# A change to a kernel

A Trainium2 kernel in raw Bass. Each change is traced through the code before it is run; then its result is given, and at the end why.

## The inputs

From the reference program:

~~~python
D_MODEL = 1024
BATCH = 1
SEQ = 512
DEPTH = 1
D_CONV = 1024
CONV_WIDTH = 31
RWKV_HEAD = 64
RWKV_HEADS = D_MODEL // RWKV_HEAD
D_RWKV = RWKV_HEADS * RWKV_HEAD
DECAY_LORA = 64
AAA_LORA = 64
TS_WIDTH = 3 * D_RWKV + DECAY_LORA + AAA_LORA
SPLITS = (D_CONV, 2 * D_CONV, 3 * D_CONV, 3 * D_CONV + TS_WIDTH, 3 * D_CONV + TS_WIDTH + D_RWKV, 3 * D_CONV + TS_WIDTH + D_RWKV + D_MODEL)
D_IN = 3 * D_CONV + TS_WIDTH + D_RWKV + 2 * D_MODEL
RWKV_SPLITS = (D_RWKV, 2 * D_RWKV, 3 * D_RWKV, 3 * D_RWKV + DECAY_LORA)
RMS_EPS = 1e-6
LN_EPS = 1e-5
GN_EPS = 64e-5
L2_EPS = 1e-12
DEPTH_2 = 2
CHUNK = 64
N_META = 16
Q_BLOCK = 128
N_A = max(1, DEPTH_2 // 2)
N_B = DEPTH_2 - N_A
N_HEADS = 8
A_HEAD_DIM = D_MODEL // N_HEADS
A_KV_HEADS = 2
IDX_HEADS = 8
IDX_DIM = 64
TOPK_MAX = 256
A_Q = N_HEADS * A_HEAD_DIM
A_KV = A_KV_HEADS * A_HEAD_DIM
A_IDXQ = IDX_HEADS * IDX_DIM
A_IN = A_Q + 2 * A_KV + A_IDXQ + IDX_DIM + IDX_HEADS
B_HEAD_DIM = D_MODEL // (2 * N_HEADS)
def setup_inputs(seed=0):
    out = dict(first_inputs(seed))
    for name, value in second_inputs(seed + 1).items():
        if name != "x":
            out[name + "_2"] = value
    return out
def setup_inputs(seed=0):
    import zlib
    import numpy as np
    out = dict(_drawn_inputs(seed))
    spreads = {}
    factors = {'ada_b': 3.27,
     'conv_b': 7.898,
     'conv_ln_b': 8.0,
     'rwkv_w2': 7.831,
     'rwkv_a0': 3.773,
     'rwkv_gn_b': 7.48,
     'qn_a_2': 5.697,
     'kn_a_2': 5.196,
     'lam_q1_2': 4.857,
     'lam_k1_2': 4.694,
     'lam_q2_2': 6.633,
     'conv_b_2': 4.414,
     'kn_b_2': 3.287,
     'qn_b_2': 3.739,
     'subln_b_2': 2.695}
    for name, (base, spread) in spreads.items():
        noise = np.random.default_rng([zlib.crc32(name.encode()), seed]).standard_normal(out[name].shape)
        drawn = base * np.exp(spread * noise) if base else spread * noise
        out[name] = __import__('jax').numpy.asarray(drawn.astype(out[name].dtype))
    for name, factor in factors.items():
        out[name] = (out[name] * factor).astype(out[name].dtype)
    return out
~~~

## The kernel

This version passes the check below. Parts that the changes do not touch are left out, as marked.

~~~python
from contextlib import ExitStack
from itertools import chain
import math
import numpy as np
import concourse.bass as bass
from concourse import mybir
F32 = mybir.dt.float32
F32R = mybir.dt.float32r
ALU = mybir.AluOpType
ACT = mybir.ActivationFunctionType
P = 128
S = 512
T = 528
HT = 264
LATE = 516
# ... lines 16 to 40 left out
    at = 0
# ... lines 42 to 53 left out
CI, CONE, CBLK, CPAIR, CLEV = 0, 128, 256, 384, 512
# ... lines 55 to 116 left out
SIGNALS = {
    "sums": "x_sum mod_sum table mean_sum var_sum stats_sum meta_sum res_a_sum ffn0_sum res_b_sum",
# ... lines 119 to 123 left out
    "b_sums": "lam_sum kb_sum vb_turned qb_sum ob_sum",
# ... lines 125 to 136 left out
    "act_b": "lam_exp kb_sq kb_log kb_rs Vb qb_sq qb_log qb_rs",
    "act_b_maps": "b_exp b_scaled b_PT_act b_o ob_sq ob_log ob_rs ob_hi",
    "lo_dve": "lo_dve gate_half ada_dve",
    "dve_start": "x_squares x_normed mod_half mod_part mod gsb gs hg h u",
    "dve_pair": "A R K To tap conv cols shift_zero low mix cs dd kk_max dd_gap cs_mid kk k_mod b_raw B rk "
                "Tt Mt To_first bv X XT Rp Ph gn_mean gn_g gn_b os",
    "dve_out": "y mm conv_add conv_sum mean conv_centred conv_sq conv_normed conv_gated y2 gated mixed m x2",
    "dve_norm": "n0 x3_squares stats_0 stats_1 stats_meta",
    "dve_a": "ki_raw wi qi score ka_raw round above equal ranks picked ka va qa_raw qa",
# ... lines 146 to 153 stand in the diff
}
SIGNAL_OF = {step: name for name, steps in SIGNALS.items() for step in steps.split()}
class Tally:
# ... lines 157 to 161 left out
    def up(self, step, *key):
        name = SIGNAL_OF[step]
        n = self.n[name] = self.n.get(name, 0) + 1
        assert not self.known or self.value[(step, *key)] == n, (step, key)
        assert self.known or (step, *key) not in self.value, (step, key)
        self.value[(step, *key)] = n
        return self.sems[name], 1
    def at(self, step, *key):
        assert not self.known or (step, *key) in self.value, (step, key)
        return self.sems[SIGNAL_OF[step]], self.value.get((step, *key), 1)
# ... lines 172 to 174 left out
    def wait_ge(self, sem, value):
        if self.seen.get(id(sem), 0) < value:
            self.seen[id(sem)] = value
            self.engine.wait_ge(sem, value)
# ... lines 179 to 181 left out
def build(nc, wall, xT, vecs, consts, onehot, relt, lora, metaT, outT, gdram, odram):
    ctx = ExitStack()
    with ctx:
        tally = Tally(lambda name: ctx.enter_context(nc.semaphore("s_" + name)))
# ... lines 186 to 194 stand in the diff
        s_raw = [ctx.enter_context(nc.semaphore(f"s_raw{i}")) for i in range(NRAW)]
        s_ada = [ctx.enter_context(nc.semaphore(f"s_ada{i}")) for i in range(16)]
        s_c, s_con, s_x, s_xb, s_tab, s_gd, s_lora, s_od, s_res, s_meta, s_tz, s_out = (
            ctx.enter_context(nc.semaphore(n)) for n in
            ("s_c", "s_con", "s_x", "s_xb", "s_tab", "s_gd", "s_lora", "s_od", "s_res", "s_meta", "s_tz", "s_out"))
        s_ol = [ctx.enter_context(nc.semaphore(n)) for n in ("s_ol0", "s_ol1")]
        cur = [0]
        def keep(name, cols, dt=F32, parts=P):
            t = sb(name, cur[0], cols, dt, parts)
            cur[0] += (cols * 4 + 31) // 32 * 32
            return t
        raw = [keep(f"raw{i}", SLOT) for i in range(NRAW)]
        whi = [keep(f"whi{i}", SLOT, F32R) for i in range(NSPL)]
        wlo = [keep(f"wlo{i}", SLOT, F32R) for i in range(NSPL)]
        vec = keep("vec", NV)
        con = keep("con", NC)
# ... lines 211 to 216 stand in the diff
        def col_of(name, j, n):
            return vec[:, VEC[name] + j:VEC[name] + j + n]
        def cst(first, n=128, parts=P):
            return con[0:parts, first:first + n]
        epscol = {x: con[:, CEPS + n:CEPS + n + 1] for n, x in enumerate(EPS)}
        ident, ones, blk = cst(CI), cst(CONE), cst(CBLK)
        omu, ka1, kk256 = own[:, 0:25], own[:, 25:33], own[:, 33:41]
        hhi = grid(sb("hhi", top, 8 * S, F32R), 8)
        hlo = grid(sb("hlo", top + 16384, 8 * S, F32R), 8)
        u = grid(sb("u", top + 32768, 8 * 542), 8)
        uv = u[:, :, 30:542]
        z1 = top + 32768 + 8 * 542 * 4
        xt = grid(sb("xt", z1, 8 * S), 8)
        sq0 = grid(sb("sq", z1 + 16384, 2 * S), 2)
        acc0 = sb("acc", z1 + 20480, S)
        rstd0 = sb("rstd", z1 + 22528, S)
        hg = grid(sb("hg", z1 + 24576, 2 * S), 2)
        sg = grid(sb("sg", z1 + 28672, 2 * S), 2)
        macc = sb("macc", z1 + 32768, S)
        oh = sb("oh", z1 + 40960, NG, F32, 32)
        rt = sb("rt", z1 + 40960 + NG * 4, 8, F32, 32)
        gsb = sb("gsb", z1 + 40960 + NG * 4 + 32, NG, F32, 8)
        shelf = [top + SLOT * 4 * n for n in range(8)], [z1 + 47104 + SLOT * 4 * n for n in range(8)]
        group_bank = (2, 7, 3, 6, 4, 5)
        early = [sb(f"early{g}{kp}", shelf[g % 2][4 * (g // 2) + kp], SLOT) for g, kp in EARLY]
        sc = small[:, 0:8]
        gs = small[:, 8:16]
        ca = [sb("ca0", z1, S), sb("ca1", z1 + 2048, S)]
        m = [z1 + 4096]
        def tmp(name, cols, parts=P):
            t = sb(name, m[0], cols, F32, parts)
            m[0] += cols * 4
# ... lines 249 to 301 left out
        x2 = grid(sb("x2", z1 + 20480, 8 * S), 8)
        assert HOFF - 2 * 8 * T * 4 >= z1 + 53248
        sq3, acc3 = grid(sb("sq_f", z1 + 44672, 2 * S), 2), grid(sb("acc_f", z1 + 48768, 2 * S), 2)
        rstd3 = sb("rstd_f", z1 + 52864, S)
        sqm = grid(sb("sqm", z1 + 54912, 128), 8)
        NOFF = HOFF - 2 * 8 * T * 4
        m = [top]
        def blockmem(name, cols, dt=F32, parts=P):
            t = sb(name, m[0], cols, dt, parts)
            m[0] += (cols * 4 + 31) // 32 * 32
            assert m[0] <= NOFF, name
            return t
        nhi, nlo = grid(sb("nhi", NOFF, 8 * T, F32R), 8), grid(sb("nlo", NOFF + 8 * T * 4, 8 * T, F32R), 8)
        sq = grid(blockmem("sq3", 2 * T), 2)
        acc, rstd = blockmem("acc3", 536), blockmem("rstd3", 536)
# ... lines 317 to 320 left out
        olo_a = grid(sb("olo_a", m[0], 8 * T, F32R), 8)
# ... lines 322 to 337 left out
        ohi_a = grid(sb("ohi_a", m[0] - 9 * T * 4, 8 * T, F32R), 8)
        sqh, vTb = acc, sq
# ... lines 340 to 349 left out
        olo_b = grid(sb("olo_b", m[0], 8 * T, F32R), 8)
        kB = grid(blockmem("kB", 8 * T), 8)
        Vb = grid(blockmem("Vb", 5 * 1024), 5)
        ohi_b = grid(sb("ohi_b", m[0], 8 * T, F32R), 8)
        qB = grid(blockmem("qB", 8 * T), 8)
        Lb = grid(blockmem("Lb", 6 * T), 6)
        PTb = [grid(blockmem("PTb", 5 * P), 5)]
# ... lines 357 to 362 stand in the diff
                return [(PS[:, b, 0:n], first, n)]
            return [(PS[:, b + p, 0:n // 2], first + p * n // 2, n // 2) for p in range(2)]
        def psv(n, b):
            return PS[:, b, 0:n] if n <= 512 else PS[:, b:b + 2, 0:n // 2]
# ... lines 367 to 370 left out
        def late_rows(i):
            return rows_of(i, T - LATE)
# ... lines 373 to 425 left out
        def tensor(e):
# ... lines 427 to 465 left out
            def x_sum():
                on.wait_ge(s_con, 16)
                on.wait_ge(*at("x_squares", 7))
                e.matmul(PS[:, 1, :], ones, acc0[:, :], start=True, stop=True).then_inc(*up("x_sum"))
# ... lines 470 to 513 left out
            def prep(j):
# ... lines 515 to 523 left out
                e.matmul(PS[:, b, :], blk, tB[:, :], start=True, stop=True).then_inc(*up("kk_sum", j))
# ... lines 525 to 528 left out
            def core(j):
# ... lines 530 to 593 left out
                e.matmul(PS[:, b, :], blk, rr[j % 2][:, :], start=True, stop=True).then_inc(*up("bonus", j))
# ... lines 595 to 640 left out
            def side(j):
# ... lines 642 to 658 left out
                e.matmul(PS[:, b, :], blk, oc[:, :], start=True, stop=True).then_inc(*up("oc_sum", j))
# ... lines 660 to 662 left out
                e.matmul(PS[:, b, :], blk, sqo[:, :], start=True, stop=True).then_inc(*up("gn_sum", j))
# ... lines 664 to 673 left out
            for j in range(8):
# ... lines 675 to 680 left out
                full("rwkv_out", yhi, ylo, halves(S, b), y_ready if j == 0 else None)
                if j == 5:
                    on.wait_ge(*at("oc", 7))
                    on.wait_ge(*at("conv_sum"))
                    e.matmul(PS[:, 6, :], ones, acc2[:, :], start=True, stop=True).then_inc(*up("mean_sum"))
            for j in range(8):
# ... lines 687 to 689 left out
                full("w_in", hhi, hlo, halves(S, b))
                if j == 2:
                    on.wait_ge(*at("conv_sq", 7))
                    e.matmul(PS[:, 7, :], ones, acc1[:, :], start=True, stop=True).then_inc(*up("var_sum"))
            for j in range(8):
                b = j % 4
                on.wait_ge(*(at("gsig", j + 4) if j < 4 else at("gated", j - 4)))
                full("conv_out", yhi, ylo, halves(S, b), (lambda k: on.wait_ge(*at("y2", k))) if j == 0 else None)
            for j in range(8):
                b = j % 4
                on.wait_ge(*(at("gated", j + 4) if j < 4 else at("x2", j - 4)))
                full("out", mhi, mlo, halves(S, b), (lambda k: on.wait_ge(*at("m", k))) if j == 0 else None)
# ... lines 702 to 723 left out
                while later:
                    later.pop(0)()
            def sums(src, n, b, mat):
# ... lines 727 to 732 stand in the diff
                flush()
                return b
# ... lines 735 to 743 stand in the diff
                    on.wait_ge(*at(name + "_squares", 7))
                    bank_free(6, (name + "_log",))
                    sums(acc, n, 6, ones).then_inc(*up(name + "_sum"))
                later.append(rest)
            def first_stats():
                on.wait_ge(*at("x3_squares", 7))
                bank_free(6, ("stats_log",), ("stats_1",))
                e.matmul(PS[:, 6, :], ones, acc3[:, 0, :], start=True, stop=True)
                e.matmul(PS[:, 7, :], ones, acc3[:, 1, :], start=True, stop=True).then_inc(*up("stats_sum"))
                on.wait_ge(*at("meta_sq"))
                bank_free(4, ("stats_meta",))
                for k in range(8):
                    q = e.matmul(PS[:, 5, 0:16], ones, sqm[:, k, :], start=(k == 0), stop=(k == 7))
                q.then_inc(*up("meta_sum"))
            later.append(first_stats)
            def steps_of(what, b, hi_, lo_, rhs=None, k0=0, n=T):
                for k, _ in enumerate(product(what, hi_, lo_, halves(n, b, T - n), rhs, k0=k0)):
# ... lines 761 to 770 left out
            def made_a():
# ... lines 772 to 785 left out
                for name, n in (("ka", 2), ("va", 2), ("qa", 8)):
                    for k in range(n):
                        b = banks[name, k] = pair_of_banks(("Vk", k) if name == "va" else (name + "_log", k))
                        yield from steps_of("a_in", b, nhi, nlo)
                        def norm(name=name, k=k, b=b):
# ... lines 791 to 793 left out
                            else:
                                on.wait_ge(*at(name + "_sq", k))
                                sums(sqh, T, b, ones).then_inc(*up(name + "_sum", k))
# ... lines 797 to 825 left out
            def attend_a():
# ... lines 827 to 842 left out
                def turn(n):
                    h, i = steps[n]
                    q0, nq, w = rows_of(i)
                    L = La[:, n % 3, :]
# ... lines 847 to 880 left out
            def residual(what, name, hi_, lo_, rhs, n, n_units=1, first=0):
                for j in range(8):
                    b = pair_of_banks((name, j))
                    for c in range(n_units):
                        full(what, hi_, lo_, halves(n, b, T - n), (lambda k: on.wait_ge(*at(rhs, k))) if j == 0 else None,
# ... lines 886 to 888 left out
            def ffn(layer, rhs):
                for j in range(22):
                    for n in range(2):
                        normed(f"up{layer}", ("U", layer, j, n), (lambda k: on.wait_ge(*at(rhs, k))) if j == n == 0 else None,
                               (T, LATE)[layer])
                residual(f"down{layer}", f"ffn{layer}", fhi[layer], flo[layer], f"f{layer}", (T, S)[layer], 3)
            residual("a_out", "res_a", ohi_a, olo_a, "oa", T, first=6)
            ffn(0, "res_a_n")
            on.wait_ge(*at("lam_pr"))
            bank_free(4, ("lam_exp",))
# ... lines 899 to 912 stand in the diff
                    yield from steps_of("b_kv", b, nhi, nlo)
                    def turn_vb(h=h, b=b):
                        on.wait_ge(*at("vb", h))
                        turn_v(vTb[:, h % 2, :], b).then_inc(*up("vb_turned", h))
                    later.append(turn_vb)
                    yield
                for j in range(8):
                    b = pair_of_banks(("res_b1", j))
                    yield from steps_of("b_out", b, ohi_b, olo_b, (lambda k: on.wait_ge(*at("ob", k))) if j == 0 else None, n=LATE)
                    yield
            def attend():
# ... lines 924 to 931 left out
                def scores(n, maps):
                    h, i = steps[n]
                    q0, nq, w = late_rows(i)
                    on.wait_ge(*at("qb", h))
                    on.wait_ge(*at("kb", h))
                    wide = w > 512
                    for s in maps:
                        scores_free((4, 5) if wide else (4 + s,), ("b_max", n, s))
                    m_ = HT if wide else 136 if w > 144 else min(w, 72)
                    for lo in range(0, w, m_):
                        hi_ = min(lo + m_, w)
                        for s in maps:
                            out = PS[0:nq, 4 + lo // HT, 0:HT] if wide else PS[0:nq, 4 + s, lo:hi_]
                            q = e.matmul(out, qB[rowsof[s], h, q0:q0 + nq], kB[rowsof[s], h, lo:hi_], start=True, stop=True)
                            if hi_ == w:
                                q.then_inc(*up("b_scores", n, s))
                def turn(n):
                    h, i = steps[n]
                    q0, nq, w = late_rows(i)
                    L = Lb[:, 2 * (n % 3), :]
                    whole, rem = w // P, w % P
                    b, c0 = rest_at(w)
                    on.wait_ge(*at("b_weights", n))
# ... lines 955 to 977 left out
                for n in range(N + 6):
# ... lines 979 to 985 left out
                    if wide:
                        scores(n, (1,))
                    yield
                    if 2 <= n <= N + 1:
# ... lines 990 to 998 stand in the diff
            residual("b_out", "res_b", ohi_b, olo_b, "ob", LATE, first=4)
            ffn(1, "res_b_n")
            flush()
            assert count.next == NU
        def scalar(e):
# ... lines 1004 to 1010 left out
            def act(out, src, func, **kw):
                if func in (ACT.Ln, ACT.Exp):
                    log_exp()
                elif func in (ACT.Sigmoid, ACT.Silu, ACT.Tanh):
                    table[0] = func
                return e.activation(out, src, func, **kw)
# ... lines 1017 to 1031 left out
            def power(dst, n, b, scale, eps, log, rsqrt):
                log_exp()
                dst = dst[:, T - n:T] if n > S else dst[:, 0:n]
                act(sv(dst, n), psv(n, b), ACT.Ln, scale=scale, bias=epscol[eps]).then_inc(*up(*log))
                on.wait_ge(*at(*log))
                act(dst, dst, ACT.Exp, scale=-0.5).then_inc(*up(*rsqrt))
            on.wait_ge(s_c, 16)
            act(sc, vec[:, VEC["c"]:VEC["c"] + 8], ACT.Silu).then_inc(*up("sc"))
            for k in range(8):
# ... lines 1041 to 1043 left out
                act(sq0[:, k % 2, :], xt[:, k, :], ACT.Square).then_inc(*up("x_sq", k))
# ... lines 1045 to 1100 left out
            def prep(j):
# ... lines 1102 to 1105 left out
                on.wait_ge(*at("cols"))
                on.wait_ge(*at("mix", j, 1))
                act(tB[:, :], kx[j % 2][:, :], ACT.Square, scale=kk256[:, j:j + 1]).then_inc(*up("kk_sq", j))
# ... lines 1109 to 1129 left out
            def core(j):
                def turned(name, dst, step):
                    on.wait_ge(*at("turned", name, j))
                    act(dst[:, :, :], by4(PS[:, banks[name, j], :]), ACT.Copy).then_inc(*up(step, j))
# ... lines 1134 to 1172 left out
            def side(j):
# ... lines 1174 to 1182 left out
                act(sqo[:, :], oc[:, :], ACT.Square).then_inc(*up("gn_sq", j))
# ... lines 1184 to 1204 left out
            def squares(*ks):
                for k in ks:
# ... lines 1207 to 1209 left out
                    act(t1b[:, k % 2, :], uv[:, k, :], ACT.Square).then_inc(*up("conv_square", k))
# ... lines 1211 to 1241 left out
            for j in range(8):
# ... lines 1243 to 1253 left out
                act(sq3[:, 0, :], x2[:, j, :], ACT.Square)
                act(sq3[:, 1, :], Hx[:, j, :], ACT.Square).then_inc(*up("x3_sq", j))
            act(sqm[:, :, :], H[:, :, 0:16], ACT.Square).then_inc(*up("meta_sq"))
# ... lines 1257 to 1262 left out
                flush()
            def head_norm(name, k, dst, b, scale, prior):
                flush()
# ... lines 1266 to 1271 stand in the diff
                    power(sqh, LATE, 4, scale, 1e-6, (name + "_log", k), (name + "_rs", k))
                later.append(rest)
            def norm_end(name, n):
                def rest():
                    on.wait_ge(*at(name + "_sum"))
# ... lines 1277 to 1294 left out
            def turned_v(dst, k, b):
                act(dst[:, 0:4, k * P:(k + 1) * P], grid(PS[:, b, :], 4), ACT.Copy)
                return act(dst[0:16, 4, k * P:(k + 1) * P], PS[0:16, b + 1, 0:P], ACT.Copy)
            def made_a():
# ... lines 1299 to 1310 left out
                for name, n in (("ka", 2), ("va", 2), ("qa", 8)):
                    for k in range(n):
# ... lines 1313 to 1318 left out
                        else:
# ... lines 1320 to 1323 left out
                            act(sqh[:, 0:T], (kT if name == "ka" else qall)[:, k, :], ACT.Square).then_inc(*up(name + "_sq", k))
                            def norm(name=name, k=k):
                                on.wait_ge(*at(name + "_sum", k))
# ... lines 1327 to 1392 left out
            def residual(what, name, gname, gj, n, n_units):
                c = T - n
                for j in range(8):
# ... lines 1396 to 1405 left out
                    act(sq[:, j % 2, c:], H[:, j, c:], ACT.Square).then_inc(*up(name + "_sq", j))
# ... lines 1407 to 1429 left out
            act(lam[:, 2:4], PS[:, 4, 0:2], ACT.Exp).then_inc(*up("lam_exp"))
            for h in range(7):
                normed()
                head_norm("qb", h, qB[:, h, T - LATE:], 4, 1.0 / 64, ("qb", h - 1) if h else None)
            passed()
            on.wait_ge(*at("unit", count.next - 1))
            for k in range(8):
                act(nhi[:, k, :], H[:, k, :], ACT.Copy, scale=col("kv_norm_g_2", k)).then_inc(*up("n2_hi", k))
                if k == 3:
                    head_norm("qb", 7, qB[:, 7, T - LATE:], 4, 1.0 / 64, ("qb", 6))
            def made_beside():
                for h in range(8):
# ... lines 1442 to 1447 stand in the diff
                        power(sqh, T, banks["kb", h], 1.0 / 64, 1e-6, ("kb_log", h), ("kb_rs", h))
                    later.append(norm_k)
                    yield
                    yield from steps_of(8, 3)
                    def turn_vb(h=h):
                        on.wait_ge(*at("vb_turned", h))
                        turned_v(Vb, h, banks["vb", h]).then_inc(*up("Vb", h))
# ... lines 1455 to 1459 left out
            def attend():
# ... lines 1461 to 1465 left out
                def scores(n):
                    h, i = steps[n]
                    q0, nq, w = late_rows(i)
                    on.wait_ge(*at("b_neg", n))
                    for s in range(2):
                        L = Lb[0:nq, 2 * (n % 3) + s, 0:w]
                        act(L, L, ACT.Exp, bias=cell(n, s, 1), accum_out=cell(n, s, 2)).then_inc(*up("b_exp", n, s))
                def weights(n):
                    h, i = steps[n]
                    q0, nq, w = late_rows(i)
                    L = Lb[0:nq, 2 * (n % 3), 0:w]
                    on.wait_ge(*at("b_inv", n))
# ... lines 1478 to 1491 left out
                def apply(n):
# ... lines 1493 to 1495 left out
                    if n % 5 == 0 and h > 2:
                        on.wait_ge(*at("ob", h - 3))
                    act(oTb[:, h % 3, q0:q0 + nq], PS[:, 7, 0:nq], ACT.Copy).then_inc(*up("b_o", n))
                    if n % 5 == 4:
# ... lines 1500 to 1505 stand in the diff
                        weights(n - 1)
                    yield
                    if 3 <= n <= N + 2:
# ... lines 1509 to 1515 left out
                    if n >= 8 and n % 5 == 3:
                        h = n // 5 - 1
                        on.wait_ge(*at("ob_sum", h))
                        power(sqb, LATE, 4, 1.0 / 128, 1e-6, ("ob_log", h), ("ob_rs", h))
                    if n >= 10 and n % 5 == 0:
                        h = n // 5 - 2
                        on.wait_ge(*at("ob_f", h))
                        act(ohi_b[:, h, T - LATE:], oTb[:, h % 3, T - LATE:], ACT.Copy).then_inc(*up("ob_hi", h))
# ... lines 1524 to 1526 left out
            residual(b_last, "res_b", "ln_ffn_g_2", 8, LATE, 1)
# ... lines 1528 to 1530 left out
        def vector(e):
# ... lines 1532 to 1546 left out
            def ahead(upto):
                for i in count.ahead(upto):
                    if units[i][0] == "ada":
                        gate_step(i)
                    elif LO[i] == "lo_dve":
                        w = slice(0, units[i][3] * P)
                        on.wait_ge(*at("hi", i))
                        e.tensor_tensor(wlo[slot[i]][:, w], room_of(i)[:, w], whi[slot[i]][:, w].bitcast(F32),
                                        ALU.subtract).then_inc(*up("lo_dve", i))
# ... lines 1556 to 1562 left out
            def accumulate(k, src, dst, name, first_free=None):
                if k == 0:
                    e.tensor_copy(dst, src).then_inc(*up(name, k))
                else:
                    on.wait_ge(*at(name, k - 1))
                    e.tensor_tensor(dst, dst, src, ALU.add).then_inc(*up(name, k))
# ... lines 1569 to 1581 left out
            def mod_end(g):
                on.wait_ge(*at("mod_sum", g))
                sums = PS[:, group_bank[g], 0:4]
                e.tensor_tensor(mod[:, 4 * g:4 * g + 4], sums, vec[:, VEC["ada_b"] + 4 * g:VEC["ada_b"] + 4 * g + 4],
                                ALU.add).then_inc(*up("mod", g))
            def h_half(r):
# ... lines 1588 to 1592 left out
                for k in range(4 * r, 4 * r + 4):
# ... lines 1594 to 1599 left out
                    e.tensor_tensor(hlo[:, k, :], hg[:, k % 2, :], hhi[:, k, :].bitcast(F32), ALU.subtract).then_inc(*up("h", k))
# ... lines 1601 to 1612 left out
                    part_of((k + 4) // 5)
            part_of(3)
            count.next = count.done = 16
            h_half(0)
# ... lines 1617 to 1622 stand in the diff
            def convolution():
                for j in range(8):
                    on.wait_ge(*at("u", j))
                    if j == 0:
# ... lines 1627 to 1657 left out
            def fill(j):
                for kind, p, n in fills(j):
# ... lines 1660 to 1662 left out
                    if kind in ("low", "mix"):
                        mu = 24 if kind == "low" else 8 * n + p
                        dst = lw if kind == "low" else (rr, kx, vx)[n][p % 2]
                        q = shifts.index((kind, p, n))
                        on.wait_ge(*at("cols"))
# ... lines 1668 to 1670 left out
                        e.scalar_tensor_tensor(dst[:, :], PS[:, k % 2, :], omu[:, mu:mu + 1], zs[q % 2][:, 0:S],
                                               ALU.mult, ALU.add).then_inc(*up(kind, p, n))
                    yield
            def prep(j):
# ... lines 1675 to 1687 left out
                e.tensor_tensor(dd[:, 16:24], dd[:, 0:8], dd[:, 8:16], ALU.subtract).then_inc(*up("dd_gap", j))
                on.wait_ge(*at("dd_gap", j))
                e.tensor_tensor(dd[:, 16:23], dd[:, 16:23], dd[:, 1:8], ALU.subtract)
                e.tensor_tensor(c3, c3, dd[:, 0:8].unsqueeze(2).broadcast_to([P, 8, C]), ALU.subtract).then_inc(*up("cs_mid", j))
# ... lines 1692 to 1720 left out
            def core(j):
# ... lines 1722 to 1727 left out
                def off(lev):
# ... lines 1729 to 1744 left out
                e.tensor_tensor(X[:, :, :], eye8, by8(PS[:, banks["XT", j], :]), ALU.subtract).then_inc(*up("X", j, 0))
                on.wait_ge(*at("To_crossed", j))
                e.tensor_tensor(by_bank(XT), eye2.unsqueeze(1).unsqueeze(1).broadcast_to([P, 2, 4, 64]),
                                crossed_banks([banks["To", j, r] for r in range(2)]), ALU.subtract).then_inc(*up("XT", j, 0))
# ... lines 1749 to 1752 left out
                for lev in range(1, 6):
# ... lines 1754 to 1756 left out
                    if lev < 5:
# ... lines 1758 to 1760 left out
                        e.tensor_tensor(by_bank(X), by_bank(X), crossed_banks([banks["X", j, lev, r] for r in range(2)]),
                                        ALU.subtract).then_inc(*up("X", j, lev))
                    on.wait_ge(*at("XT_sum", j, lev))
                    e.tensor_tensor(XT[:, :, :], XT[:, :, :], by8(PS[:, banks["XT", j, lev], :]),
                                    ALU.subtract).then_inc(*up("XT", j, lev))
# ... lines 1766 to 1799 left out
            def cut_rows():
                for k in range(8):
                    on.wait_ge(*at("y_hi", k))
                    e.tensor_tensor(ylo[:, k, :], keep8[:, k, :] if k < 7 else os_[:, :], yhi[:, k, :].bitcast(F32),
                                    ALU.subtract).then_inc(*up("y", k))
# ... lines 1805 to 1809 left out
            def norm_steps():
# ... lines 1811 to 1822 left out
                for k in range(8):
                    e.tensor_tensor(uv[:, k, :], uv[:, k, :], mean[:, :], ALU.subtract).then_inc(*up("conv_centred", k))
# ... lines 1825 to 1841 left out
            for j in range(8):
# ... lines 1843 to 1849 left out
                for k in {5: (0, 1, 2), 6: (3, 4), 7: (5, 6, 7)}.get(j, ()):
# ... lines 1851 to 1854 left out
                    e.tensor_tensor(ylo[:, k, :], uv[:, k, :], yhi[:, k, :].bitcast(F32), ALU.subtract).then_inc(*up("y2", k))
            for j in range(8):
# ... lines 1857 to 1863 left out
                e.tensor_tensor(mlo[:, j, :], mm[:, j, :], mhi[:, j, :].bitcast(F32), ALU.subtract).then_inc(*up("m", j))
            def operand_lo(k, gcol, name, c=0):
                e.scalar_tensor_tensor(nlo[:, k, c:], H[:, k, c:], gcol, nhi[:, k, c:].bitcast(F32), ALU.mult,
                                       ALU.subtract).then_inc(*up(name, k))
            def rest(j):
# ... lines 1869 to 1871 left out
                accumulate(j, sq3[:, :, :], acc3[:, :, :], "x3_squares")
# ... lines 1873 to 1894 left out
                b = a_pair()
                i = passed()
                flush()
                return b, i
# ... lines 1899 to 1907 stand in the diff
                later.append(end)
            def first_stats():
                on.wait_ge(*at("stats_sum"))
                e.tensor_scalar(rstd[:, 16:T], PS[:, 6, :], 1e-6 / 1024, 1e-12, ALU.mult, ALU.add).then_inc(*up("stats_0"))
# ... lines 1912 to 1925 left out
            def made_a():
# ... lines 1927 to 1944 left out
                for name, n in (("ka", 2), ("va", 2), ("qa", 8)):
                    for k in range(n):
# ... lines 1947 to 1951 left out
                        else:
                            dst = kT[:, k, :] if name == "ka" else qall[:, k, :]
                            evac(dst, b, i, name + "_raw", k)
                            def norm(name=name, k=k, dst=dst):
                                on.wait_ge(*at(name + "_rs", k))
                                e.scalar_tensor_tensor(dst, dst, col("kn_a_2") if name == "ka" else gq[:, 0:1], sqh[:, 0:T], ALU.mult,
# ... lines 1958 to 2025 left out
            def attend_a():
# ... lines 2027 to 2062 left out
                for n in range(N + 4):
# ... lines 2064 to 2072 left out
                    if n >= 4 and steps[n - 4][1] == 4:
                        h = steps[n - 4][0]
                        on.wait_ge(*at("oa_hi", h))
                        e.tensor_tensor(olo_a[:, h, :], qall[:, h, :], ohi_a[:, h, :].bitcast(F32),
                                        ALU.subtract).then_inc(*up("oa", h))
                    yield
            run(SELECT, a=attend_a(), s=nothing(), d=select(), r=rounds(), g=made_a())
            def residual(name, gname, gj, n, n_units, after=None):
                c0, last = T - n, n == S
                def rest(j):
                    on.wait_ge(*at(name + "_hi", j))
                    operand_lo(j, col(gname, gj + j), name + "_n", c0)
                    on.wait_ge(*at(name + "_sq", j))
# ... lines 2086 to 2098 left out
            def ffn(layer, gname=None, gj=0):
                c = 16 * layer
                for j in range(22):
                    for n in range(2):
# ... lines 2103 to 2107 left out
                        evac(U0[layer][n][:, 2 + T - (T, LATE)[layer]:2 + T], b, i, "U", layer, j, n, n=(T, LATE)[layer])
# ... lines 2109 to 2120 left out
                    e.tensor_tensor(flo[layer][:, j, c:], V2[1][:, c:], fhi[layer][:, j, c:].bitcast(F32),
                                    ALU.subtract).then_inc(*up(f"f{layer}", j))
# ... lines 2123 to 2125 left out
            pr, vl = lam[0:64, 0:2], VEC["lam"]
            e.tensor_tensor(pr, vec[0:64, vl:vl + 2], vec[0:64, vl + 2:vl + 4], ALU.mult).then_inc(*up("lam_pr"))
            on.wait_ge(*at("lam_exp"))
            e.tensor_tensor(lam[:, 4:5], lam[:, 3:4], lam[:, 2:3], ALU.subtract).then_inc(*up("lam_diff"))
            on.wait_ge(*at("lam_diff"))
            e.tensor_scalar(lam[:, 4:5], lam[:, 4:5], -LAM_INIT, None, ALU.add).then_inc(*up("lam"))
            for h in range(8):
# ... lines 2133 to 2135 left out
                if h < 7:
                    head_norm("qb", h, qB[:, h, T - LATE:], gq[:, 1:2], b, i)
            q7 = qB[:, 7, T - LATE:]
            evac(q7, b, i, "qb_raw", 7, n=LATE)
# ... lines 2140 to 2145 stand in the diff
            later.append(norm_q)
            def made_beside():
                for h in range(8):
                    b = a_pair()
                    yield from steps_of(8, 3)
                    i = count.take()
                    evac(kB[:, h, :], b, i, "kb_raw", h)
                    def norm_k(h=h):
                        on.wait_ge(*at("kb_rs", h))
                        e.scalar_tensor_tensor(kB[:, h, :], kB[:, h, :], col("kn_b_2"), sqh[:, 0:T], ALU.mult,
# ... lines 2156 to 2161 stand in the diff
                    i = count.take()
                    if h > 1:
                        on.wait_ge(*at("vb_turned", h - 2))
                    evac(vTb[:, h % 2, :], b, i, "vb", h)
                    ahead(i + 3)
                    yield
                for j in range(8):
# ... lines 2169 to 2172 left out
                    Hj = sv(H[:, j, T - LATE:], LATE)
                    e.tensor_tensor(Hj, psv(LATE, b), Hj, ALU.add).then_inc(*up("res_b1", j))
                    ahead(i + 3)
                    yield
            def attend():
# ... lines 2178 to 2182 left out
                def scores(n, s):
                    h, i = steps[n]
                    q0, nq, w = late_rows(i)
                    L = Lb[0:nq, 2 * (n % 3) + s, 0:w]
# ... lines 2187 to 2190 left out
                    e.tensor_tensor_reduce(sv(L, w), pv, sv(tz(h, i, T - LATE), w), 1.0, LOW, ALU.add, ALU.max,
                                           cells(n, 0)[:, s:s + 1]).then_inc(*up("b_max", n, s))
                    if s:
                        on.wait_ge(*at("b_max", n, 1))
                        e.tensor_scalar(cells(n, 1), cells(n, 0), -1.0, None, ALU.mult).then_inc(*up("b_neg", n))
                def inverse(n):
                    sums = cells(n, 2)
                    on.wait_ge(*at("b_exp", n, 1))
                    e.reciprocal(sums, sums).then_inc(*up("b_inv", n))
                    on.wait_ge(*at("b_inv", n))
                    e.tensor_tensor(sums[:, 1:2], sums[:, 1:2], lam[0:late_rows(steps[n][1])[1], 4:5], ALU.mult).then_inc(*up("b_lam", n))
                def weights(n):
                    h, i = steps[n]
                    q0, nq, w = late_rows(i)
                    L, sums = [Lb[0:nq, 2 * (n % 3) + s, 0:w] for s in range(2)], cells(n, 2)
                    on.wait_ge(*at("b_lam", n))
                    on.wait_ge(*at("b_scaled", n))
                    e.scalar_tensor_tensor(L[0], L[1], sums[:, 1:2], L[0], ALU.mult, ALU.add).then_inc(*up("b_weights", n))
                def turn(n):
# ... lines 2210 to 2221 left out
                    e.tensor_copy(pt[0:rem, whole, 0:nq], PS[0:rem, b, c0:c0 + nq]).then_inc(*up("b_PT", n))
                for n in range(N + 6):
                    wide = n < N and steps[n][1] == 3
                    if 1 <= n <= N:
# ... lines 2226 to 2231 stand in the diff
                    yield
                    if wide:
                        scores(n, 1)
# ... lines 2235 to 2239 left out
                    if n >= 9 and n % 5 == 4:
                        h = n // 5 - 1
                        on.wait_ge(*at("ob_rs", h))
                        e.scalar_tensor_tensor(oTb[:, h % 3, T - LATE:], oTb[:, h % 3, T - LATE:], gsub, sqb[:, T - LATE:T], ALU.mult,
                                               ALU.mult).then_inc(*up("ob_f", h))
                    if n >= 10 and n % 5 == 0:
                        h = n // 5 - 2
                        on.wait_ge(*at("ob_hi", h))
                        e.tensor_tensor(olo_b[:, h, T - LATE:], oTb[:, h % 3, T - LATE:], ohi_b[:, h, T - LATE:].bitcast(F32),
                                        ALU.subtract).then_inc(*up("ob", h))
# ... lines 2250 to 2253 left out
            residual("res_b", "ln_ffn_g_2", 8, LATE, 1, after=("res_b1",))
# ... lines 2255 to 2257 left out
        def gpsimd(e):
            on = Waits(e)
            count = Count()
            def ahead(upto):
                for i in count.ahead(upto):
                    if units[i][0] != "ada" and LO[i] == "lo_pool":
                        w = slice(0, units[i][3] * P)
                        on.wait_ge(*at("hi", i))
                        e.tensor_tensor(wlo[slot[i]][:, w], room_of(i)[:, w], whi[slot[i]][:, w].bitcast(F32),
                                        ALU.subtract).then_inc(*up("lo_pool", i))
# ... lines 2268 to 2334 left out
        def sync(e):
# ... lines 2336 to 2358 left out
            e.dma_start(con[:, :], consts).then_inc(s_con, 16)
# ... lines 2360 to 2393 left out
            on.wait_ge(*at("ffn0_squares", 7))
# ... lines 2395 to 2429 left out
def lay_out(x):
# ... lines 2431 to 2449 left out
    cols = lambda a: np.asarray(a).reshape(-1, P).T
# ... lines 2451 to 2456 left out
    lam = np.zeros((P, 4), np.float32)
# ... lines 2458 to 2479 left out
~~~

## The check

Each version is built for the chip and then run in the instruction-level simulator with its race detector on. The run must end, and the outputs must be finite and agree with the reference within bounds. A version can fail by a data race, a semaphore race, a deadlock, NaN or inf, wrong values, a read of memory that it has not written, or a refusal by the build. The simulator fills memory that was never written with NaN and refuses most reads of bytes that still belong to an earlier tile.

## Change 1, to the kernel above

~~~diff
--- before.py
+++ after.py
@@ -146,8 +146,8 @@
     "dve_a_maps": "a_max a_neg a_inv a_PT oa",
     "dve_rows": "res_a1 res_a res_a_n res_a_squares ffn0 ffn0_n ffn0_squares res_b1 res_b res_b_n res_b_squares ffn1 n2",
     "dve_ffn": "U_zero U tap1 taps f_gated f0 f1",
-    "dve_b": "lam_pr lam_diff lam kb_raw kb vb qb_raw qb",
-    "dve_b_maps": "b_max b_neg b_inv b_lam b_weights b_PT ob_f ob",
+    "dve_b": "lam_pr lam_diff lam kb_raw kb_lo kb vb qb_raw qb_lo qb",
+    "dve_b_maps": "b_max b_neg b_inv b_lam b_weights b_PT ob_lo ob_f ob",
     "lo_pool": "lo_pool",
     "pool_start": "u_zero",
     "pool_a": "TZ H_scaled mask_sum mask_neg mask bias",
@@ -186,9 +186,13 @@
         up, at = tally.up, tally.at
         base = 16512
         room = 229344
+        at_byte = {}
         def sb(name, off, cols, dt=F32, parts=P):
             assert base + off + cols * 4 <= room, (name, off + cols * 4)
+            at_byte[name] = off
             return nc.alloc_sbuf_tensor_at(name, [parts, cols], dt, offset=base + off)
+        def cut_of(name, cols):
+            return sb(name + "_cut", at_byte[name], cols, F32R)
         def grid(t, k):
             return t.rearrange("p (k n) -> p k n", k=k)
         PS = ctx.enter_context(nc.psum_tensor("PS", [P, 8, 512], F32))
@@ -211,6 +215,7 @@
         mod = keep("mod", 24)
         small = keep("small", 88)
         own = keep("own", 48)
+        onesr, blkr = keep("onesr", P, F32R), keep("blkr", P, F32R)
         top = cur[0]
         def col(name, j=0):
             return vec[:, VEC[name] + j:VEC[name] + j + 1]
@@ -357,6 +362,8 @@
         oTb = grid(blockmem("oT", 3 * T), 3)
         PTb.append(grid(blockmem("PTb2", 5 * P), 5))
         sqb = blockmem("sqb", 536)
+        sq_hi = grid(cut_of("sq3", 2 * T), 2)
+        sqh_lo, sqb_lo = cut_of("acc3", 536), cut_of("sqb", 536)
         stt_b, lam = small[:, 16:48], small[:, 48:56]
         def halves(n, b, first=0):
             if n <= 512:
@@ -727,6 +734,11 @@
                 for out, lo, w in halves(n, b, T - n):
                     q = e.matmul(out, mat, src[:, lo:lo + w], start=True, stop=True)
                 return q
+            def cut_sums(hi_, lo_, n, b, mat):
+                for out, lo, w in halves(n, b, T - n):
+                    e.matmul(out, mat[:, :], hi_[:, lo:lo + w], start=True, stop=False)
+                    q = e.matmul(out, mat[:, :], lo_[:, lo:lo + w], start=False, stop=True)
+                return q
             def normed(what, then, rhs=None, n=T):
                 b = pair_of_banks(then)
                 full(what, nhi, nlo, halves(n, b, T - n), rhs)
@@ -735,9 +747,9 @@
             def head_norm(name, k, mat):
                 flush()
                 def rest():
-                    on.wait_ge(*at(name + "_sq", k))
+                    on.wait_ge(*at(name + "_lo", k))
                     bank_free(4, (name + "_log", k))
-                    sums(sqh, LATE, 4, mat).then_inc(*up(name + "_sum", k))
+                    cut_sums(sq_hi[:, k % 2, :], sqh_lo, LATE, 4, mat).then_inc(*up(name + "_sum", k))
                 later.append(rest)
             def norm_end(name, n):
                 def rest():
@@ -899,14 +911,14 @@
             e.matmul(PS[:, 4, 0:2], con[0:64, CONE:CONE + 128], lam[0:64, 0:2], start=True, stop=True).then_inc(*up("lam_sum"))
             for h in range(8):
                 normed("b_q", ("qb_raw", h), (lambda k: on.wait_ge(*at("ffn0_n", k))) if h == 0 else None, LATE)
-                head_norm("qb", h, blk)
+                head_norm("qb", h, blkr)
             def made_beside():
                 for h in range(8):
                     b = banks["kb", h] = pair_of_banks(("kb_log", h))
                     yield from steps_of("b_kv", b, nhi, nlo, (lambda k: on.wait_ge(*at("n2", k))) if h == 0 else None)
                     def norm_k(h=h, b=b):
-                        on.wait_ge(*at("kb_sq", h))
-                        sums(sqh, T, b, blk).then_inc(*up("kb_sum", h))
+                        on.wait_ge(*at("kb_lo", h))
+                        cut_sums(sq_hi[:, h % 2, :], sqh_lo, T, b, blkr).then_inc(*up("kb_sum", h))
                     later.append(norm_k)
                     yield
                     b = banks["vb", h] = pair_of_banks(("Vb", h))
@@ -990,9 +1002,9 @@
                         turn(n - 2)
                     if n >= 8 and n % 5 == 3:
                         h = n // 5 - 1
-                        on.wait_ge(*at("ob_sq", h))
+                        on.wait_ge(*at("ob_lo", h))
                         scores_free((4, 5), ("ob_log", h))
-                        sums(sqb, LATE, 4, ones).then_inc(*up("ob_sum", h))
+                        cut_sums(olo_b[:, h, :], sqb_lo, LATE, 4, onesr).then_inc(*up("ob_sum", h))
                     yield
                 free2[4], free2[6] = [*free_s[4], *free_s[5]], [*free_t[0], *free_o[0]]
             run("g" * 16 + 8 * BESIDE + AFTER, a=attend(), g=made_beside())
@@ -1266,6 +1278,8 @@
                 on.wait_ge(*at(name + "_raw", k))
                 if prior:
                     on.wait_ge(*at(*prior))
+                on.wait_ge(*(at("qb_sum", k - 2) if k > 1 else at("ffn0_squares", 7)))
+                act(sq_hi[:, k % 2, T - LATE:T], dst, ACT.Square)
                 act(sqh[:, T - LATE:T], dst, ACT.Square).then_inc(*up(name + "_sq", k))
                 def rest():
                     on.wait_ge(*at(name + "_sum", k))
@@ -1442,6 +1456,8 @@
                     yield from steps_of(8, 3)
                     on.wait_ge(*at("kb_raw", h))
                     on.wait_ge(*(at("kb", h - 1) if h else at("qb", 7)))
+                    on.wait_ge(*(at("vb_turned", h - 2) if h > 1 else at("qb_sum", 6 + h)))
+                    act(sq_hi[:, h % 2, :], kB[:, h, :], ACT.Square)
                     act(sqh[:, 0:T], kB[:, h, :], ACT.Square).then_inc(*up("kb_sq", h))
                     def norm_k(h=h):
                         on.wait_ge(*at("kb_sum", h))
@@ -1500,6 +1516,7 @@
                         on.wait_ge(*at("b_o", n))
                         if h:
                             on.wait_ge(*at("ob_f", h - 1))
+                        act(olo_b[:, h, T - LATE:], oTb[:, h % 3, T - LATE:], ACT.Square)
                         act(sqb[:, T - LATE:T], oTb[:, h % 3, T - LATE:], ACT.Square).then_inc(*up("ob_sq", h))
                 for n in range(N + 6):
                     if 1 <= n <= N:
@@ -1617,6 +1634,9 @@
             ahead(17)
             h_half(1)
             vm, ve = VEC["rwkv_mu"], VEC["rwkv_k_a"]
+            on.wait_ge(s_con, 16)
+            e.tensor_copy(onesr[:, :], ones)
+            e.tensor_copy(blkr[:, :], blk)
             e.tensor_scalar(omu, vec[:, vm:vm + 25], -1.0, 1.0, ALU.mult, ALU.add)
             e.tensor_scalar(ka1, vec[:, ve:ve + 8], -1.0, 1.0, ALU.mult, ALU.add)
             e.tensor_scalar(kk256, vec[:, VEC["rwkv_k_k"]:VEC["rwkv_k_k"] + 8], 256.0, None, ALU.mult).then_inc(*up("cols"))
@@ -1899,9 +1919,14 @@
             def evac(dst, b, i, *name, n=T):
                 on.wait_ge(*at("unit", i))
                 e.tensor_tensor(sv(dst, n), psv(n, b), sv(rstd[:, T - n:T], n), ALU.mult).then_inc(*up(*name))
+            def squares_lo(name, k, n=LATE):
+                on.wait_ge(*at(name + "_sq", k))
+                e.tensor_tensor(sqh_lo[:, T - n:T], sqh[:, T - n:T], sq_hi[:, k % 2, T - n:T].bitcast(F32),
+                                ALU.subtract).then_inc(*up(name + "_lo", k))
             def head_norm(name, k, dst, gcol, b, i):
                 flush()
                 evac(dst, b, i, name + "_raw", k, n=LATE)
+                squares_lo(name, k)
                 def end():
                     on.wait_ge(*at(name + "_rs", k))
                     e.scalar_tensor_tensor(dst, dst, gcol, sqh[:, T - LATE:T], ALU.mult, ALU.mult).then_inc(*up(name, k))
@@ -2140,6 +2165,8 @@
             for k in range(8):
                 on.wait_ge(*at("n2_hi", k))
                 operand_lo(k, col("kv_norm_g_2", k), "n2")
+                if k == 3:
+                    squares_lo("qb", 7)
             def norm_q():
                 on.wait_ge(*at("qb_rs", 7))
                 e.scalar_tensor_tensor(q7, q7, gq[:, 1:2], sqh[:, T - LATE:T], ALU.mult, ALU.mult).then_inc(*up("qb", 7))
@@ -2156,6 +2183,7 @@
                                                ALU.mult).then_inc(*up("kb", h))
                     later.append(norm_k)
                     ahead(i + 3)
+                    squares_lo("kb", h, T)
                     yield
                     b = a_pair()
                     yield from steps_of(8, 3)
@@ -2226,6 +2254,11 @@
                         inverse(n - 1)
                     if n < N:
                         scores(n, 0)
+                    if n >= 8 and n % 5 == 3:
+                        h = n // 5 - 1
+                        on.wait_ge(*at("ob_sq", h))
+                        e.tensor_tensor(sqb_lo[:, T - LATE:T], sqb[:, T - LATE:T], olo_b[:, h, T - LATE:].bitcast(F32),
+                                        ALU.subtract).then_inc(*up("ob_lo", h))
                     yield
                     if n < N and not wide:
                         scores(n, 1)
~~~

### Trace

1. Hunks in order.
- `SIGNALS`: `kb_lo` and `qb_lo` join `dve_b`, `ob_lo` joins `dve_b_maps`.
- `sb` records offsets; `cut_of` allocates an F32R alias at a recorded offset.
- `onesr`, `blkr`: 128 columns each, before `top`.
- Aliases: `sq_hi` on `sq3`, `sqh_lo` on `acc3`, `sqb_lo` on `sqb`.
- TensorE: `cut_sums` replaces `sums` for qb, kb and ob, and waits for `_lo`.
- ScalarE: an extra Square into `sq_hi` (qb, kb) or `olo_b` (ob), with new waits for qb and kb.
- VectorE: copies of `ones` and `blk`; `squares_lo` for qb 0 to 6, qb 7 and kb; an ob subtract in the first phase of the attention iteration.

2. Space. `keep` rounds 512 bytes to 512, so `top` and all that hangs on it move by 1024 bytes. `blockmem` must stay under `NOFF`, and `z1 + 53248` under the same value. `HOFF`, `SLOT` and the A-block tiles are in left-out lines, so the sum cannot be formed. The three aliases add no bytes. 1 KiB is small; no overrun is shown.

3. Names. `blockmem("sq3", 2 * T)` and `blockmem("acc3", 536)` go through `sb`, so `at_byte` holds "sq3" and "acc3"; the earlier variables `sq3, acc3` carry the names "sq_f" and "acc_f". `sqb` is allocated one line before its alias. `sqh, vTb = acc, sq`, hence `sqh_lo` is `sqh` itself, and `sq_hi` is `vTb`.

4. Is the in-place subtract sound? `squares_lo` reads `sqh` and `sq_hi` and writes `sqh_lo` at identical addresses with `tensor_tensor`. The Trainium skill's overlap warning concerns single-source operations in two-port modes and shifted ranges; two SBUF inputs rule those modes out. The original square is not needed later: `power` overwrites `sqh` after `qb_sum` or `kb_sum`, and `end` reads that. Closed.

5. Operands. Both matmul operands of `cut_sums` are F32R, all produced under an F32R name by ScalarE or VectorE: `sq_hi`, `sqh_lo`, `olo_b`, `sqb_lo`, `onesr`, `blkr`. For n = 516, `halves` gives banks 4 and 5, columns 12..269 and 270..527, 258 each. Each bank receives start on hi, then lo with start False; no other group opens in that bank between them. For kb, n = 528 gives two halves of 264. Written columns match: `T - LATE` = 12 for q and ob, 0 for kb. The two terms sum to the square, so values hold.

6. `onesr` and `blkr`. Who writes them before the first read? VectorE copies them after `on.wait_ge(s_con, 16)`, ahead of the instruction that increments `cols`. The first reader is qb_sum 0, which waits for `qb_lo` 0, incremented far later on the same VectorE queue, which is strict FIFO. The DMA into `con` already serves `x_sum`, on which this point depends. Closed.

7. qb slots. k = 0, 1 wait for `ffn0_squares` 7, the last VectorE read of `sq`. k = 2 waits for `qb_sum` 0, k = 6 for `qb_sum` 4; k = 7 waits for `qb_sum` 5, same parity. `qb_sum` k comes after `qb_lo` k, so VectorE's read of the slot is covered too. The increment is only on the second Square; ScalarE is FIFO, so the first is complete as well. Cycle? VectorE evacuates (`qb_raw`), then waits `qb_sq`; ScalarE needs `qb_raw`, `qb` k-1 and the older sum. `qb` k-1 is queued by VectorE's `flush()` before that evacuation. No cycle.

8. qb 7. ScalarE issues `n2_hi` 3, then head_norm 7. VectorE waits `n2_hi` 3, then `squares_lo("qb", 7)`. `qb_raw` 7 is emitted before the k loop. TensorE's deferred sum then waits `qb_lo` 7. Closed.

9. kb and `vTb` share slots. kb 0 waits `qb_sum` 6, kb 1 `qb_sum` 7, kb 2 `vb_turned` 0, kb 7 `vb_turned` 5: each is the last TensorE reader of that slot, or follows it. Reverse direction: may VectorE write `vTb[:, h % 2, :]` for vb h while TensorE reads `sq_hi` for `kb_sum` h? `evac` waits for the vb unit. TensorE matmuls complete in program order, so that unit covers `kb_sum` h if the deferred `norm_k` is flushed within the vb unit. VectorE's own `norm_k` waits `kb_rs` h and is deferred over the same stretch. The flush point inside `steps_of` is left out; the (8, 3) argument that VectorE and ScalarE pass to theirs suggests an in-unit flush, but the printed lines do not prove it.

10. kb cycle. VectorE: `kb_raw` h, `ahead`, wait `kb_sq` h, all in one slot of the generator. ScalarE in its same slot needs `kb_raw` h, `kb` h-1, and `vb_turned` h-2. All are earlier work; VectorE waits for `vb_turned` h-2 at vb h itself, and kb h comes before that. No cycle in the printed lines.

11. `olo_b` shares bytes with `kB`: both start at the same `m[0]`. ScalarE now writes `olo_b[:, h, 12:]` when step 5h+4 is applied. Does TensorE still read `kB[:, h]`? Scores read row h only in steps 5h to 5h+4. The write follows `b_o` of step 5h+4, which needs that step's weights and hence its scores. Other heads use other rows. For h = 0 this is step 4, for h = 7 step 39. Closed.

12. The later write of `olo_b` at `ob` h: VectorE waits `ob_hi`, after `ob_f`, `ob_rs`, `ob_log`, `ob_sum`. The last follows TensorE's read of the hi square. `sqb` for head h is rewritten only after `ob_f` h-1. Closed.

13. Does the new VectorE wait hang? At n = 8 VectorE performs `scores(8, 0)`, then waits `ob_sq` 0, before `scores(8, 1)` and `b_neg` 8. ScalarE must reach `apply(4)` without needing `b_neg` 8. Even if its `weights(7)` stood ahead of that apply, it needs only `b_inv` 7 from `inverse(7)`, already issued. The lines that place `scores(n)` and `apply` are left out. The exponentials need both maps, and VectorE delivers map 1 in its second phase or, for wide steps, the third; so ScalarE's `scores` would sit naturally after the apply. A generator slot between the phases could also matter, since ScalarE there may wait on VectorE's same slot; the `BESIDE` string is left out. Open, with no cycle shown. At n = 43 no scores remain, so the last head is safe.

14. Signal counts. Each new step is emitted once per key: `qb_lo` 0..7, `kb_lo` 0..7, `ob_lo` 0..7, from VectorE alone, on semaphores only VectorE raises. No mixed increments.

15. Weighing. The riskiest new access on memory is `sq_hi` against `vTb`, closed for ScalarE's writes by `at("vb_turned", h - 2)` and for VectorE's by the unit wait, given the flush. The riskiest wait is `ob_sq` in the first phase of the attention iteration, where a deadlock would arise if unseen order were unfavourable. No printed line leads to a failure; the forecast is a pass, with deadlock the leading alternative.

Verdict before the run: it passes the check (chance of passing: 66 in 100).

### Result

The version passed the check.

## Why change 1 passed

A near version failed with a data race:

~~~text
RaceCondition: Single-core race (core 0)
READ(qB_200) without proper synchronization with prior op WRITE(ohi_b_199) which is Activation instruction #1038, but this READ is only synchronized with Activation instructions through #1037.
Prior Instruction I-19676 : ACT Activation wait:S[s_dve_b]>=25 out=[dt.float32r@ohi_b_199_set+3708:[[4224, 128], [1, 516]]] in=[dt.float32@qB_200_set+3708:[[4224, 128], [1, 516]], 0, 1, 0] func=ActivationFunctionType.Square 
Current Instruction I-19677 : ACT Activation out=[dt.float32@acc3_160_set+12:[[536, 128], [1, 516]]] in=[dt.float32@qB_200_set+3708:[[4224, 128], [1, 516]], 0, 1, 0] func=ActivationFunctionType.Square  update:S[s_act_b]++1
~~~

From that version to this one (the hunks that bear on the fault; 4 others are left out):

~~~diff
--- before.py
+++ after.py
@@ -363,5 +363,5 @@
         PTb.append(grid(blockmem("PTb2", 5 * P), 5))
         sqb = blockmem("sqb", 536)
-        sq_hi = ohi_b[:, 7, :]
+        sq_hi = grid(cut_of("sq3", 2 * T), 2)
         sqh_lo, sqb_lo = cut_of("acc3", 536), cut_of("sqb", 536)
         stt_b, lam = small[:, 16:48], small[:, 48:56]
@@ -1279,5 +1279,6 @@
                 if prior:
                     on.wait_ge(*at(*prior))
-                act(sq_hi[:, T - LATE:T], dst, ACT.Square)
+                on.wait_ge(*(at("qb_sum", k - 2) if k > 1 else at("ffn0_squares", 7)))
+                act(sq_hi[:, k % 2, T - LATE:T], dst, ACT.Square)
                 act(sqh[:, T - LATE:T], dst, ACT.Square).then_inc(*up(name + "_sq", k))
                 def rest():
~~~

The place most easily broken was the buffer for the high part of the square. In the near version `sq_hi = ohi_b[:, 7, :]`. `ohi_b` is placed at `m[0]` just before `qB = grid(blockmem("qB", 8 * T), 8)`, so row 7 of both is the same bytes. The message names that pair: instruction I-19676 reads `qB_200_set+3708` and writes `ohi_b_199_set+3708`, and 7 × 528 + 12 = 3708. I-19677 then reads the same row for the full square, with no wait on the write. The wait value 25 fits head 7: three lam steps, three for each of seven heads, then `qb_raw` 7. Even in order, the second Square would read squared data, and q7 itself would be lost (not run).

`sq_hi = grid(cut_of("sq3", 2 * T), 2)` moves the target to the `sq3` bytes, apart from `qB` and `acc3`, so both Squares read an intact `dst`. That buffer has other users, so the qb Square waits for `at("qb_sum", k - 2) if k > 1 else at("ffn0_squares", 7)`: slot k % 2 is reused only after its last sum. The deciding rule, that on ScalarE a read needs a wait or an explicit drain after a prior write to the same bytes even though both are on one engine, is what the message points to.

The trace in hindsight. The forecast was right. Steps 3 and 7 decide it: they place `sq_hi` on `sq3` and follow the slots through k = 7, though no step asks whether a Square target overlaps its source in `qB`. Step 3 is false in "`sqb` is allocated one line before its alias": `sqb_lo` stands two lines below `sqb`, with `sq_hi` between. Among the other numbers, 258 columns per half, steps 4 and 39, and n = 43 recount as written. Step 9 rested on a guess about the flush inside `steps_of`, step 13 on left-out placement of `scores` and `apply`, step 2 on an unformed space total. The pass settles those: no overrun in the build, and in the simulator no reported race on `vTb`, no deadlock. It does not settle races or hangs on the chip.

To carry over. When a scratch result is placed under an alias of a phase buffer, work out its byte offset against the source operand of the same instruction and of the next one, then check the wait that frees each reused slot.
